# A change to a kernel

A Trainium2 kernel in Tile. Each change is traced through the code before it is run; then its result is given, and at the end why.

## The reference

~~~python
import jax, jax.numpy as jnp
from jax import lax
import numpy as np
D_MODEL = 1024
BATCH = 1
SEQ = 1024
DEPTH = 1
ATT_HEAD_DIM = 64
ATT_HEADS = (D_MODEL // 2) // ATT_HEAD_DIM
ATT_W = ATT_HEADS * ATT_HEAD_DIM
IDX_HEADS = 4
IDX_DIM = 64
TOPK_MAX = 256
Q_BLOCK = 128
HG_KDIM = 128
HG_VDIM = 128
HG_HEADS = (D_MODEL // 2) // HG_VDIM
HG_W = HG_HEADS * HG_VDIM
HG_CHUNK = 64
MIX_W = ATT_W + HG_W
D_FF = 4 * D_MODEL
ROPE_THETA = 10000.0
ALPHA = (2.0 * DEPTH) ** 0.25
BETA = (8.0 * DEPTH) ** -0.25
LN_EPS = 1e-5
RMS_EPS = 1e-6
SPLIT_SIZES = (ATT_W, ATT_W, ATT_W,
               IDX_HEADS * IDX_DIM, IDX_DIM, IDX_HEADS,
               HG_HEADS * HG_KDIM, HG_HEADS * HG_KDIM,
               HG_W, HG_W)
N_IN_COLS = sum(SPLIT_SIZES)
kernel_name = "hymba_dsa_hgrn2_deepnorm"
def _split_points():
    pts, acc = [], 0
    for s in SPLIT_SIZES[:-1]:
        acc += s
        pts.append(acc)
    return pts
def layer_norm(x, g, b):
    xf = x.astype(jnp.float32)
    mu = jnp.mean(xf, axis=-1, keepdims=True)
    var = jnp.mean(jnp.square(xf - mu), axis=-1, keepdims=True)
    y = (xf - mu) * lax.rsqrt(var + LN_EPS) * g.astype(jnp.float32) + b.astype(jnp.float32)
    return y.astype(x.dtype)
def rope(x, pos):
    half = x.shape[-1] // 2
    inv = jnp.power(ROPE_THETA, -jnp.arange(half, dtype=jnp.float32) / half)
    ang = pos[:, None] * inv[None, :]
    cos = jnp.cos(ang)[None, :, None, :]
    sin = jnp.sin(ang)[None, :, None, :]
    xf = x.astype(jnp.float32)
    x1, x2 = xf[..., :half], xf[..., half:]
    return jnp.concatenate([x1 * cos - x2 * sin, x2 * cos + x1 * sin], axis=-1).astype(x.dtype)
def dsa_attention(q, k, v, iq, ik, iw):
    B, S, H, D = q.shape
    topk = min(TOPK_MAX, S // 4)
    n_blocks = S // Q_BLOCK
    kpos = jnp.arange(S, dtype=jnp.int32)
    bidx = jnp.arange(B, dtype=jnp.int32)[:, None, None]
    scale = D ** -0.5
    def block(i):
        start = i * Q_BLOCK
        qb = lax.dynamic_slice_in_dim(q, start, Q_BLOCK, axis=1)
        iqb = lax.dynamic_slice_in_dim(iq, start, Q_BLOCK, axis=1)
        iwb = lax.dynamic_slice_in_dim(iw, start, Q_BLOCK, axis=1)
        qpos = start + jnp.arange(Q_BLOCK, dtype=jnp.int32)
        logits = jnp.einsum('bqhd,bsd->bqhs', iqb, ik).astype(jnp.float32)
        score = jnp.einsum('bqh,bqhs->bqs', iwb.astype(jnp.float32), jax.nn.relu(logits))
        causal = kpos[None, :] <= qpos[:, None]
        score = jnp.where(causal[None], score, -jnp.inf)
        _, idx = lax.top_k(score, topk)
        valid = idx <= qpos[None, :, None]
        ks = k[bidx, idx]
        vs = v[bidx, idx]
        s = jnp.einsum('bqhd,bqkhd->bhqk', qb, ks).astype(jnp.float32) * scale
        s = jnp.where(valid[:, None], s, -jnp.inf)
        p = jax.nn.softmax(s, axis=-1).astype(v.dtype)
        return jnp.einsum('bhqk,bqkhd->bqhd', p, vs)
    out = lax.map(block, jnp.arange(n_blocks, dtype=jnp.int32))
    return out.transpose(1, 0, 2, 3, 4).reshape(B, S, H * D)
def hgrn2(q, f_logit, inp, gate, lb, norm_g):
    B, S, Hh, K = q.shape
    V = inp.shape[-1]
    C = HG_CHUNK
    N = S // C
    f = lb[None, None] + (1.0 - lb[None, None]) * jax.nn.sigmoid(f_logit.astype(jnp.float32))
    logf = jnp.log(f)
    kk = 1.0 - f
    def chunks(a):
        return a.reshape(B, N, C, Hh, a.shape[-1]).transpose(1, 0, 3, 2, 4)
    qc, kc, vc, lc = chunks(q.astype(jnp.float32)), chunks(kk), chunks(inp.astype(jnp.float32)), chunks(logf)
    tri = jnp.arange(C)[:, None] >= jnp.arange(C)[None, :]
    def step(state, xs):
        qh, kh, vh, lh = xs
        b = jnp.cumsum(lh, axis=-2)
        o_inter = jnp.einsum('bhck,bhkv->bhcv', qh * jnp.exp(b), state)
        diff = b[:, :, :, None, :] - b[:, :, None, :, :]
        decay = jnp.exp(jnp.where(tri[None, None, :, :, None], diff, -jnp.inf))
        a = jnp.einsum('bhtk,bhtsk,bhsk->bhts', qh, decay, kh)
        o = o_inter + jnp.einsum('bhts,bhsv->bhtv', a, vh)
        b_last = b[:, :, -1:, :]
        new_state = jnp.exp(b_last[:, :, 0, :])[..., None] * state + \
            jnp.einsum('bhsk,bhsv->bhkv', kh * jnp.exp(b_last - b), vh)
        return new_state, o
    s0 = jnp.zeros((B, Hh, K, V), jnp.float32)
    _, o = lax.scan(step, s0, (qc, kc, vc, lc))
    o = o.transpose(1, 0, 3, 2, 4).reshape(B, S, Hh, V)
    o = o * lax.rsqrt(jnp.mean(jnp.square(o), axis=-1, keepdims=True) + RMS_EPS) * norm_g.astype(jnp.float32)
    o = o * jax.nn.silu(gate.astype(jnp.float32))
    return o.reshape(B, S, Hh * V).astype(inp.dtype)
def setup_inputs(seed: int = 0) -> dict:
    key = jax.random.key(seed)
    ks = jax.random.split(key, 12)
    f32 = jnp.float32
    x = jax.random.normal(ks[0], (BATCH, SEQ, D_MODEL), f32)
    w_in = jax.random.normal(ks[1], (DEPTH, D_MODEL, N_IN_COLS), f32) * D_MODEL ** -0.5
    w_o = jax.random.normal(ks[2], (DEPTH, MIX_W, D_MODEL), f32) * (MIX_W ** -0.5 * BETA)
    lb_logits = jax.random.normal(ks[3], (DEPTH + 1, HG_HEADS, HG_KDIM), f32) * 0.5
    hg_norm_g = 1.0 + 0.02 * jax.random.normal(ks[4], (DEPTH, HG_HEADS, HG_VDIM), f32)
    ln1_g = 1.0 + 0.02 * jax.random.normal(ks[5], (DEPTH, D_MODEL), f32)
    ln1_b = 0.02 * jax.random.normal(ks[6], (DEPTH, D_MODEL), f32)
    w_up = jax.random.normal(ks[7], (DEPTH, D_MODEL, D_FF), f32) * D_MODEL ** -0.5
    w_down = jax.random.normal(ks[8], (DEPTH, D_FF, D_MODEL), f32) * (D_FF ** -0.5 * BETA)
    ln2_g = 1.0 + 0.02 * jax.random.normal(ks[9], (DEPTH, D_MODEL), f32)
    ln2_b = 0.02 * jax.random.normal(ks[10], (DEPTH, D_MODEL), f32)
    return {"x": x, "w_in": w_in, "w_o": w_o, "lb_logits": lb_logits, "hg_norm_g": hg_norm_g,
            "ln1_g": ln1_g, "ln1_b": ln1_b, "w_up": w_up, "w_down": w_down,
            "ln2_g": ln2_g, "ln2_b": ln2_b}
def reference(x, w_in, w_o, lb_logits, hg_norm_g, ln1_g, ln1_b, w_up, w_down, ln2_g, ln2_b):
    B, S, _ = x.shape
    pos = jnp.arange(S, dtype=jnp.float32)
    lower_bounds = jnp.cumsum(jax.nn.softmax(lb_logits.astype(jnp.float32), axis=0), axis=0)
    idx_w_scale = (IDX_HEADS ** -0.5) * (IDX_DIM ** -0.5)
    for l in range(DEPTH):
        proj = x @ w_in[l]
        q, k, v, iq, ik, iw, hq, hf, hi, hg = jnp.split(proj, _split_points(), axis=-1)
        q = rope(q.reshape(B, S, ATT_HEADS, ATT_HEAD_DIM), pos)
        k = rope(k.reshape(B, S, ATT_HEADS, ATT_HEAD_DIM), pos)
        v = v.reshape(B, S, ATT_HEADS, ATT_HEAD_DIM)
        iq = rope(iq.reshape(B, S, IDX_HEADS, IDX_DIM), pos)
        ik = rope(ik.reshape(B, S, 1, IDX_DIM), pos)[:, :, 0, :]
        att = dsa_attention(q, k, v, iq, ik, iw * idx_w_scale)
        hgo = hgrn2(hq.reshape(B, S, HG_HEADS, HG_KDIM),
                    hf.reshape(B, S, HG_HEADS, HG_KDIM),
                    hi.reshape(B, S, HG_HEADS, HG_VDIM),
                    hg.reshape(B, S, HG_HEADS, HG_VDIM),
                    lower_bounds[l], hg_norm_g[l])
        mix = jnp.concatenate([att, hgo], axis=-1) @ w_o[l]
        x = layer_norm(ALPHA * x + mix, ln1_g[l], ln1_b[l])
        h = jnp.square(jax.nn.relu(x @ w_up[l])) @ w_down[l]
        x = layer_norm(ALPHA * x + h, ln2_g[l], ln2_b[l])
    return x
_drawn_inputs = setup_inputs
def setup_inputs(seed=0):
    import zlib
    import numpy as np
    out = dict(_drawn_inputs(seed))
    spreads = {}
    factors = {}
    for name, (base, spread) in spreads.items():
        noise = np.random.default_rng([zlib.crc32(name.encode()), seed]).standard_normal(out[name].shape)
        drawn = base * np.exp(spread * noise) if base else spread * noise
        out[name] = __import__('jax').numpy.asarray(drawn.astype(out[name].dtype))
    for name, factor in factors.items():
        out[name] = (out[name] * factor).astype(out[name].dtype)
    return out
~~~

## The kernel

This version passes the check below.

~~~python
from contextlib import ExitStack
import concourse.bass as bass
import concourse.tile as tile
from concourse import mybir
from concourse._compat import with_exitstack
F32 = mybir.dt.float32
F32R = mybir.dt.float32r
I32 = mybir.dt.int32
U8 = mybir.dt.uint8
F16 = mybir.dt.float16
AF = mybir.ActivationFunctionType
OP = mybir.AluOpType
AX = mybir.AxisListType
PSUM = bass.MemoryType.PSUM
DRAM = bass.MemoryType.DRAM
S = 1024
DM = 1024
P = 128
NT = S // P
NK = DM // P
H = 8
HD = 64
IH = 4
GH = 4
DFF = 4096
TOPK = 256
ALPHA = 2.0 ** 0.25
LN_EPS = 1e-5
RMS_EPS = 1e-6
NEG = -1.0e30
OUTCAST = -3.0e38
CQ, CK, CV, CI, CHQ, CHF, CHI, CHG = 0, 512, 1024, 1536, 1860, 2372, 2884, 3396
NI = 324
@with_exitstack
def layer(ctx, tc, x, w_in, w_o, lb_logits, hg_norm_g, ln1_g, ln1_b, w_up, w_down, ln2_g, ln2_b,
          rope_tab, ident_c, causal_c, level_c, out, probe=None):
    nc = tc.nc
    PE, ACT, DVE, POOL = nc.tensor, nc.scalar, nc.vector, nc.gpsimd
    def dma(dst, src):
        return nc.sync.dma_start(dst, src)
    def rows(ap, c0, c1, k0, nk):
        return ap[k0 * P:(k0 + nk) * P, c0:c1].rearrange("(a p) n -> p a n", p=P)
    def spread(ap, n):
        return bass.AP(tensor=ap.tensor, offset=ap.offset, ap=[[0, P], [1, n]])
    w_in, w_o, w_up, w_down, x = w_in[0], w_o[0], w_up[0], w_down[0], x[0]
    out = out[0]
    base = ctx.enter_context(tc.tile_pool(name="base", bufs=1))
    psum = ctx.enter_context(tc.tile_pool(name="psum", bufs=1, space=PSUM))
    dram = ctx.enter_context(tc.tile_pool(name="dram", bufs=1, space=DRAM))
    def bank(tag, bufs, shape=(P, 512), name="ps"):
        return psum.tile(list(shape), F32, name=name, tag=tag, bufs=bufs)
    def mm_bank(shape=(P, 512)):
        return bank("mm", 4, shape)
    def tr_bank(shape=(P, 4, P)):
        return bank("tr", 2, shape)
    def ou_bank(shape=(P, 512)):
        return bank("ou", 2, shape)
    ident = base.tile([P, P], F32, name="ident")
    dma(ident, ident_c)
    def xt_tile():
        return base.tile([P, 4, NK, P], F32R, name="xt", tag="xt", bufs=4)
    def split_out(hi, lo, src, eng=None):
        ACT.activation(hi, src, AF.Copy)
        (eng or DVE).tensor_tensor(lo, src, hi.bitcast(F32), op=OP.subtract)
    lo_count = [0]
    def weight(srcs, shape, pool_every=2):
        raw = base.tile([P] + shape, F32, name="wraw", tag="wraw", bufs=3)
        off = 0
        for s in srcs:
            n = s.shape[-1]
            if len(shape) == 2:
                dma(raw[:, :, off:off + n], s)
            else:
                dma(raw[:, off:off + n], s)
            off += n
        w = base.tile([P, 2] + shape, F32R, name="w", tag="w", bufs=5)
        lo_count[0] += 1
        split_out(w[:, 0], w[:, 1], raw, POOL if pool_every and lo_count[0] % pool_every == 0 else DVE)
        return w
    def mm3(ps, ah, al, bh, bl, first, last):
        PE.matmul(ps, ah, bh, start=first, stop=False)
        PE.matmul(ps, ah, bl, start=False, stop=False)
        PE.matmul(ps, al, bh, start=False, stop=last)
    es_s = ctx.enter_context(ExitStack())
    s_pool = es_s.enter_context(tc.tile_pool(name="s_pool", bufs=1))
    cs = s_pool.tile([P, NT, 3, 32], F32, name="cs")
    dma(cs, rope_tab)
    causal = s_pool.tile([P, 2 * P], F32, name="causal")
    dma(causal, causal_c)
    level = s_pool.tile([P, 7, P], U8, name="level")
    normg = s_pool.tile([P, 512], F32, name="normg")
    dma(normg, spread(hg_norm_g, 512))
    es_a0 = ctx.enter_context(ExitStack())
    XH = [xt_tile(), xt_tile()]
    XL = [xt_tile(), xt_tile()]
    score = [s_pool.tile([P, P * (3 + j)], F32, name=f"score{j}") for j in range(6)]
    a0 = es_a0.enter_context(tc.tile_pool(name="a0", bufs=1, reuse_waits="tile"))
    levelf = a0.tile([P, 7, P], F32, name="levelf")
    dma(levelf, level_c)
    DVE.tensor_copy(level, levelf)
    for t in range(NT):
        xn = a0.tile([P, DM], F32, name="xn", bufs=3)
        dma(xn, x[t * P:(t + 1) * P, :])
        for g in range(2):
            ps = tr_bank()
            for i in range(4):
                PE.transpose(ps[:, i], xn[:, (4 * g + i) * P:(4 * g + i + 1) * P], ident)
            split_out(XH[t // 4][:, t % 4, 4 * g:4 * g + 4, :], XL[t // 4][:, t % 4, 4 * g:4 * g + 4, :], ps)
    def natural(segs, evac):
        n = sum(b - a for a, b in segs)
        ws = [weight([rows(w_in, a, b, 2 * kp, 2) for a, b in segs], [2, n]) for kp in range(4)]
        for pr in range(4):
            ps = [mm_bank((P, n)) for _ in range(2)]
            for k in range(NK):
                w = ws[k // 2]
                for i in range(2):
                    t = 2 * pr + i
                    mm3(ps[i], XH[t // 4][:, t % 4, k, :], XL[t // 4][:, t % 4, k, :],
                        w[:, 0, k % 2, :], w[:, 1, k % 2, :], k == 0, k == NK - 1)
            for i in range(2):
                evac(2 * pr + i, ps[i])
            yield
    def transposed(segs, evac):
        ws = [weight([rows(w_in, a, b, 2 * kp, 2) for a, b in segs], [2, 512]) for kp in range(4)]
        for c in range(4):
            ps = [mm_bank() for _ in range(2)]
            for k in range(NK):
                w = ws[k // 2]
                sl = slice(c * P, (c + 1) * P)
                for i in range(2):
                    mm3(ps[i].rearrange("p (t n) -> p t n", t=4), w[:, 0, k % 2, sl], w[:, 1, k % 2, sl],
                        XH[i][:, :, k, :], XL[i][:, :, k, :], k == 0, k == NK - 1)
            for i in range(2):
                evac(c, i, ps[i])
            yield
    def rope(pool, ps, t, nh):
        pv = ps.rearrange("p (h b d) -> p h b d", h=nh, b=2)
        t1 = pool.tile([P, nh, 2, 32], F32, name="rope1", tag="rope1", bufs=2)
        t2 = pool.tile([P, nh, 2, 32], F32, name="rope2", tag="rope2", bufs=1)
        DVE.tensor_tensor(t1, pv, cs[:, t, 0:1, :].unsqueeze(1).to_broadcast([P, nh, 2, 32]), op=OP.mult)
        for b in range(2):
            DVE.tensor_tensor(t2[:, :, b, :], pv[:, :, 1 - b, :],
                              cs[:, t, 1 + b:2 + b, :].to_broadcast([P, nh, 32]), op=OP.mult)
        POOL.tensor_tensor(t1, t1, t2, op=OP.add)
        return t1.rearrange("p h b d -> p h (b d)")
    iqs = [a0.tile([P, 768], F32R, name=f"iqs{h}") for h in range(IH)]
    ikh = a0.tile([P, S], F32R, name="ikh")
    ikl = a0.tile([P, S], F32R, name="ikl")
    iw = a0.tile([P, NT, IH], F32, name="iw")
    def idx_evac(t, ps):
        r = rope(a0, ps[:, :320], t, 5)
        rr = a0.tile([P, 5, 2, HD], F32, name="ir", bufs=2)
        for i in range(2):
            POOL.tensor_copy(rr[:, :, i], r)
        rr = rr.rearrange("p h i d -> p h (i d)")
        ACT.activation(iw[:, t, :], ps[:, 320:324], AF.Copy, scale=0.0625)
        sl = slice(t * P, (t + 1) * P)
        tp = tr_bank((P, P))
        PE.transpose(tp, rr[:, 4], ident)
        split_out(ikh[:, sl], ikl[:, sl], tp)
        if t >= 2:
            sq = slice((t - 2) * P, (t - 1) * P)
            tp = tr_bank()
            for h in range(IH):
                PE.transpose(tp[:, h], rr[:, h], ident)
            for h in range(IH):
                ACT.activation(iqs[h][:, sq], tp[:, h], AF.Copy)
                DVE.tensor_tensor(iqs[h][64:, sq], tp[64:, h], iqs[h][64:, sq].bitcast(F32), op=OP.subtract)
    for _ in natural([(CI, CI + NI)], idx_evac):
        pass
    for j in range(6):
        t = j + 2
        W = P * (t + 1)
        for h in range(IH):
            for c0 in range(0, W, 512):
                n = min(512, W - c0)
                ps = mm_bank()
                PE.matmul(ps[:, :n], iqs[h][:, j * P:(j + 1) * P], ikh[:, c0:c0 + n], start=True, stop=False)
                PE.matmul(ps[:, :n], iqs[h][:, j * P:(j + 1) * P], ikl[:, c0:c0 + n], start=False, stop=True)
                sl = slice(c0, c0 + n)
                r = a0.tile([P, 512], F32, name="relu", bufs=3)
                ACT.activation(r[:, :n], ps[:, :n], AF.Relu)
                if h == 0:
                    DVE.tensor_scalar(score[j][:, sl], r[:, :n], iw[:, t, h:h + 1], None, op0=OP.mult)
                else:
                    DVE.scalar_tensor_tensor(score[j][:, sl], r[:, :n], iw[:, t, h:h + 1], score[j][:, sl],
                                             op0=OP.mult, op1=OP.add)
        POOL.affine_select(score[j][:, t * P:], score[j][:, t * P:], pattern=[[-1, P]], compare_op=OP.is_ge,
                           fill=OUTCAST, base=0, channel_multiplier=1)
    if probe and "score" in probe:
        for j in range(6):
            dma(probe["score"][j * P:(j + 1) * P, :P * (3 + j)], score[j])
    es_a0.close()
    es_h = ctx.enter_context(ExitStack())
    h_pool = es_h.enter_context(tc.tile_pool(name="h_pool", bufs=1, reuse_waits="tile"))
    HI = h_pool.tile([P, NT, 512], F32, name="HI")
    es_a1 = ctx.enter_context(ExitStack())
    a1 = es_a1.enter_context(tc.tile_pool(name="a1", bufs=1, reuse_waits="tile"))
    def topk():
        junk = s_pool.tile([P, S], F16, name="junk")
        pos = s_pool.tile([P, S], F16, name="pos")
        cnt = s_pool.tile([P, 6], F32, name="cnt")
        cur = s_pool.tile([P, 6], I32, name="cur")
        cand = s_pool.tile([P, 6], I32, name="cand")
        acc = s_pool.tile([P, 6], I32, name="acc")
        def count(thr, op):
            for j in range(6):
                W = P * (3 + j)
                DVE.tensor_scalar(junk[:, :W], score[j], 0.0 if thr is None else thr[:, j:j + 1], 0.0, op0=op,
                                  op1=OP.add, accum_out=cnt[:, j:j + 1])
        count(None, OP.is_ge)
        DVE.tensor_scalar(cur, cnt, float(TOPK), -1.0, op0=OP.is_lt, op1=OP.mult)
        yield
        for b in range(30, -1, -1):
            DVE.tensor_scalar(cand, cur, 1 << b, None, op0=OP.bitwise_xor)
            count(cand.bitcast(F32), OP.is_ge)
            DVE.tensor_scalar(acc, cnt, float(TOPK), None, op0=OP.is_ge)
            DVE.copy_predicated(cur, acc, cand)
            yield
        thr = cur.bitcast(F32)
        count(thr, OP.is_gt)
        DVE.tensor_scalar(cnt, cnt, -1.0, float(TOPK), op0=OP.mult, op1=OP.add)
        yield
        for j in range(6):
            W = P * (3 + j)
            eq = junk
            DVE.tensor_scalar(eq[:, :W], score[j], thr[:, j:j + 1], None, op0=OP.is_equal)
            DVE.tensor_tensor_scan(pos[:, :W], eq[:, :W], eq[:, :W], 0.0, op0=OP.add, op1=OP.max)
            yield
            DVE.scalar_tensor_tensor(eq[:, :W], pos[:, :W], cnt[:, j:j + 1], eq[:, :W], op0=OP.is_le, op1=OP.mult)
            DVE.scalar_tensor_tensor(score[j], score[j], thr[:, j:j + 1], eq[:, :W], op0=OP.is_gt, op1=OP.add)
            DVE.tensor_scalar(score[j], score[j], -1.0, -NEG, op0=OP.add, op1=OP.mult)
            yield
    lbs = h_pool.tile([P, 2, GH], F32, name="lbs")
    oml = h_pool.tile([P, GH], F32, name="oml")
    def lower_bound():
        raw = a1.tile([8, P], F32, name="lbraw")
        dma(raw, lb_logits.rearrange("r h k -> (r h) k"))
        ps = tr_bank((P, 8))
        PE.transpose(ps, raw, ident[:8, :8])
        e = a1.tile([P, 2, GH], F32, name="lbe")
        m = a1.tile([P, GH], F32, name="lbm")
        ACT.activation(e.rearrange("p r h -> p (r h)"), ps, AF.Copy)
        DVE.tensor_tensor(m, e[:, 0], e[:, 1], op=OP.max)
        DVE.tensor_tensor(e, e, m.unsqueeze(1).to_broadcast([P, 2, GH]), op=OP.subtract)
        ACT.activation(e, e, AF.Exp)
        DVE.tensor_tensor(m, e[:, 0], e[:, 1], op=OP.add)
        DVE.reciprocal(m, m)
        DVE.tensor_tensor(lbs[:, 0], e[:, 0], m, op=OP.mult)
        DVE.tensor_scalar(oml, lbs[:, 0], -1.0, 1.0, op0=OP.mult, op1=OP.add)
    lower_bound()
    def hi_evac(t, ps):
        ACT.activation(HI[:, t, :], ps, AF.Copy)
    hgp = {}
    def hgrn_evac(pair):
        def evac(c, half, ps):
            h = 2 * pair + c % 2
            if c < 2:
                q = a1.tile([P, 4, P], F32, name="hgq", bufs=5)
                ACT.activation(q.rearrange("p c n -> p (c n)"), ps, AF.Copy)
                hgp[h, half, "q"] = q
            else:
                f = a1.tile([P, 512], F32, name="hgf", bufs=3)
                ACT.activation(f, ps, AF.Sigmoid)
                POOL.tensor_scalar(f, f, oml[:, h:h + 1], lbs[:, 0, h:h + 1], op0=OP.mult, op1=OP.add)
                hgp[h, half, "f"] = f
        return evac
    state = {}
    def rms_scale(ss, n, eps):
        POOL.tensor_scalar(ss, ss, 1.0 / n, eps, op0=OP.mult, op1=OP.add)
        POOL.tensor_tensor(ss, ss, mhalf[:, :1].to_broadcast(list(ss.shape)), op=OP.pow)
    mhalf = base.tile([P, 1], F32, name="mhalf")
    POOL.memset(mhalf, -0.5)
    def hgrn_unit(h, half):
        q, f = hgp.pop((h, half, "q")), hgp.pop((h, half, "f"))
        kk = a1.tile([P, 4, P], F32, name="hgk", bufs=2)
        kf = kk.rearrange("p c n -> p (c n)")
        qf = q.rearrange("p c n -> p (c n)")
        tot = a1.tile([P, 512], F32, name="hgt", bufs=2)
        A = a1.tile([P, 4, P], F32, name="hgA", bufs=2)
        POOL.tensor_scalar(kf, f, -1.0, 1.0, op0=OP.mult, op1=OP.add)
        hs = slice(h * P, (h + 1) * P)
        lv = ou_bank((P, 4, P))
        for c in range(4):
            PE.matmul(lv[:, c], kk[:, c], q[:, c], start=True, stop=True)
        DVE.tensor_tensor(A, lv, ident.unsqueeze(1).to_broadcast([P, 4, P]), op=OP.mult)
        POOL.tensor_tensor(qf, qf, f, op=OP.mult)
        yield
        T, off = f, 0
        for li in range(7):
            m = 1 << li
            lv = ou_bank((P, 4, P))
            for c in range(4):
                PE.matmul(lv[:, c], kk[:, c], q[:, c], start=True, stop=True)
            DVE.copy_predicated(A, level[:, li:li + 1, :].to_broadcast([P, 4, P]), lv)
            nb = 256 // m
            T2 = T.rearrange("p (b two) -> p b two", two=2)
            qv = qf.rearrange("p (b two m) -> p b two m", two=2, m=m)
            kv = kf.rearrange("p (b two m) -> p b two m", two=2, m=m)
            POOL.tensor_tensor(qv[:, :, 1, :], qv[:, :, 1, :], T2[:, :, 0:1].to_broadcast([P, nb, m]), op=OP.mult)
            POOL.tensor_tensor(kv[:, :, 0, :], kv[:, :, 0, :], T2[:, :, 1:2].to_broadcast([P, nb, m]), op=OP.mult)
            Tn = tot[:, off:off + nb]
            POOL.tensor_tensor(Tn, T2[:, :, 0], T2[:, :, 1], op=OP.mult)
            T, off = Tn, off + nb
            yield
        tp = tr_bank()
        for c in range(4):
            PE.transpose(tp[:, c], kk[:, c], ident)
        kt = a1.tile([P, 4, P], F32, name="hgkt", bufs=2)
        ACT.activation(kt, tp, AF.Copy)
        U = ou_bank((P, 4, P))
        nu = 4 if half == 0 else 3
        for c in range(nu):
            PE.matmul(U[:, c], kt[:, c], HI[:, 4 * half + c, hs], start=True, stop=True)
        st = []
        for c in range(4):
            st.append(state.get(h))
            if c < nu:
                s = a1.tile([P, P], F32, name="hgst", bufs=9)
                if state.get(h) is None:
                    DVE.tensor_copy(s, U[:, c])
                else:
                    DVE.scalar_tensor_tensor(s, state[h], T[:, c:c + 1], U[:, c], op0=OP.mult, op1=OP.add)
                state[h] = s
        yield
        o = ou_bank((P, 4, P))
        for c in range(4):
            PE.matmul(o[:, c], A[:, c], HI[:, 4 * half + c, hs], start=True, stop=st[c] is None)
            if st[c] is not None:
                PE.matmul(o[:, c], q[:, c], st[c], start=False, stop=True)
        ss = a1.tile([P, 4], F32, name="hgss", bufs=2)
        for c in range(4):
            sq = a1.tile([P, P], F32, name="hgsq", bufs=2)
            ACT.activation(sq, o[:, c], AF.Square, accum_out=ss[:, c:c + 1])
        rms_scale(ss, P, RMS_EPS)
        for c in range(4):
            DVE.scalar_tensor_tensor(HI[:, 4 * half + c, hs], o[:, c], ss[:, c:c + 1], normg[:, hs],
                                     op0=OP.mult, op1=OP.mult)
        yield
    def hgrn(pair):
        for half in range(2):
            for u in range(2):
                yield from hgrn_unit(2 * pair + u, half)
    qd = dram.tile([S, 1024], F32, name="qd")
    kd = dram.tile([S, 1024], F32, name="kd")
    vd = dram.tile([S, 512], F32, name="vd")
    def qk_evac(dst):
        def evac(t, ps):
            r = rope(a1, ps, t, H)
            for i in range(2):
                dma(dst[t * P:(t + 1) * P].rearrange("p (h i d) -> p h i d", h=H, i=2)[:, :, i], r)
        return evac
    def v_evac(t, ps):
        r = a1.tile([P, 512], F32, name="vr", tag="rope1", bufs=2)
        ACT.activation(r, ps, AF.Copy)
        dma(vd[t * P:(t + 1) * P, :], r)
    def gate_evac(t, ps):
        g = a1.tile([P, 512], F32, name="gate", tag="rope1", bufs=2)
        ACT.activation(g, ps, AF.Sigmoid)
        DVE.tensor_tensor(g, g, ps, op=OP.mult)
        POOL.tensor_tensor(HI[:, t, :], HI[:, t, :], g, op=OP.mult)
    def step(gens, n=1):
        for g in gens:
            for _ in range(n):
                if next(g, StopIteration) is StopIteration:
                    break
    tk = topk()
    main = [natural([(CHI, CHI + 512)], hi_evac),
            transposed([(CHQ, CHQ + 256), (CHF, CHF + 256)], hgrn_evac(0)),
            transposed([(CHQ + 256, CHQ + 512), (CHF + 256, CHF + 512)], hgrn_evac(1)),
            natural([(CK, CK + 512)], qk_evac(kd)),
            natural([(CQ, CQ + 512)], qk_evac(qd)),
            natural([(CV, CV + 512)], v_evac)]
    side = [[], [], [hgrn(0)], [], [], []]
    g0 = g1 = iter(())
    for i, g in enumerate(main):
        if i == 2:
            g0 = hgrn(0)
        if i == 3:
            for _ in g0:
                pass
            g1 = hgrn(1)
        for _ in g:
            step([tk], 2)
            step([g0], 9)
            step([g1], 5)
    for _ in g1:
        pass
    for _ in tk:
        pass
    for _ in natural([(CHG, CHG + 512)], gate_evac):
        pass
    if probe and "hgo" in probe:
        for t in range(NT):
            dma(probe["hgo"][t * P:(t + 1) * P, :], HI[:, t, :])
    if probe and "bias" in probe:
        for j in range(6):
            dma(probe["bias"][j * P:(j + 1) * P, :P * (3 + j)], score[j])
    if probe and "v" in probe:
        for t in range(NT):
            pass
    es_a1.close()
    MH = [xt_tile(), xt_tile()]
    ML = [xt_tile(), xt_tile()]
    for t in range(NT):
        ps = tr_bank()
        for i in range(4):
            PE.transpose(ps[:, i], HI[:, t, i * P:(i + 1) * P], ident)
        split_out(MH[t // 4][:, t % 4, 4:, :], ML[t // 4][:, t % 4, 4:, :], ps)
    es_h.close()
    es_b = ctx.enter_context(ExitStack())
    bp = es_b.enter_context(tc.tile_pool(name="bp", bufs=1, reuse_waits="tile"))
    scale = HD ** -0.5
    VA = bp.tile([P, NT, 512], F32, name="VA")
    dma(VA, vd.rearrange("(t p) n -> p t n", p=P))
    for hp in range(4):
        att = bp.tile([P, NT, P], F32, name="att")
        for hh in range(2):
            h = 2 * hp + hh
            kn = bp.tile([P, NT, P], F32, name="kn")
            qn = bp.tile([P, NT, P], F32, name="qn")
            dma(kn, kd[:, h * P:(h + 1) * P].rearrange("(t p) n -> p t n", p=P))
            dma(qn, qd[:, h * P:(h + 1) * P].rearrange("(t p) n -> p t n", p=P))
            ks = base.tile([P, 2, S], F32R, name="ks", tag="w", bufs=5)
            qs = bp.tile([P, S], F32R, name="qs", bufs=2)
            for g in range(2):
                gs = slice(g * 512, (g + 1) * 512)
                tp = tr_bank()
                for i in range(4):
                    PE.transpose(tp[:, i], kn[:, 4 * g + i], ident)
                split_out(ks[:, 0, gs], ks[:, 1, gs], tp.rearrange("p a b -> p (a b)"))
                tp = tr_bank()
                for i in range(4):
                    PE.transpose(tp[:, i], qn[:, 4 * g + i], ident)
                tf = tp.rearrange("p a b -> p (a b)")
                ACT.activation(qs[:, gs], tf, AF.Copy)
                DVE.tensor_tensor(qs[64:, gs], tf[64:], qs[64:, gs].bitcast(F32), op=OP.subtract)
            sums = bp.tile([P, NT], F32, name="sums", bufs=2)
            o = ou_bank((P, NT, HD))
            for t in range(NT):
                W = P * (t + 1)
                mask = causal[:, P:] if t == 0 else causal if t == 1 else score[t - 2]
                pr = bp.tile([P, S], F32, name="pr", bufs=3)
                mx = bp.tile([P, 2], F32, name="mx", bufs=4)
                for ci, c0 in enumerate(range(0, W, 512)):
                    n = min(512, W - c0)
                    ps = mm_bank()
                    PE.matmul(ps[:, :n], qs[:, t * P:(t + 1) * P], ks[:, 0, c0:c0 + n], start=True, stop=False)
                    PE.matmul(ps[:, :n], qs[:, t * P:(t + 1) * P], ks[:, 1, c0:c0 + n], start=False, stop=True)
                    DVE.tensor_tensor_reduce(pr[:, c0:c0 + n], ps[:, :n], mask[:, c0:c0 + n], 1.0,
                                             -3.0e38 if ci == 0 else mx[:, 0:1], op0=OP.add, op1=OP.max,
                                             accum_out=mx[:, ci:ci + 1])
                nm = bp.tile([P, 1], F32, name="nm", bufs=4)
                POOL.tensor_scalar(nm, mx[:, (W - 1) // 512:(W - 1) // 512 + 1], -scale, None, op0=OP.mult)
                ACT.activation(pr[:, :W], pr[:, :W], AF.Exp, bias=nm, scale=scale, accum_out=sums[:, t:t + 1])
                pt = bp.tile([P, NT, P], F32, name="pt", bufs=2)
                for g in range(0, t + 1, 4):
                    n = min(4, t + 1 - g)
                    tp = tr_bank()
                    for i in range(n):
                        PE.transpose(tp[:, i], pr[:, (g + i) * P:(g + i + 1) * P], ident)
                    if (t + g // 4 + h) % 2:
                        ACT.activation(pt[:, g:g + n], tp[:, :n], AF.Copy)
                    else:
                        DVE.tensor_copy(pt[:, g:g + n], tp[:, :n])
                for g in range(t + 1):
                    PE.matmul(o[:, t], pt[:, g], VA[:, g, h * HD:(h + 1) * HD], start=g == 0, stop=g == t)
            DVE.reciprocal(sums, sums)
            DVE.tensor_tensor(att[:, :, hh * HD:(hh + 1) * HD], o, sums.unsqueeze(2).to_broadcast([P, NT, HD]),
                              op=OP.mult)
        if probe and "att" in probe:
            dma(probe["att"][:, hp * P:(hp + 1) * P].rearrange("(t p) n -> p t n", p=P), att)
        for g in range(2):
            tp = tr_bank()
            for i in range(4):
                PE.transpose(tp[:, i], att[:, 4 * g + i], ident)
            split_out(MH[g][:, :, hp, :], ML[g][:, :, hp, :], tp)
    es_b.close()
    es_s.close()
    fp = ctx.enter_context(tc.tile_pool(name="fp", bufs=1, reuse_waits="tile"))
    ACC = fp.tile([P, NT, DM], F32, name="ACC")
    def ln_consts(g, b):
        gt = fp.tile([P, DM], F32, name="lng")
        bt = fp.tile([P, DM], F32, name="lnb")
        dma(gt, spread(g, DM))
        dma(bt, spread(b, DM))
        return gt, bt
    def layer_norm(t, gb):
        st = fp.tile([P, 2, 6], F32, name="bst", bufs=2)
        mv = fp.tile([P, 2], F32, name="bmv", bufs=2)
        for i in range(2):
            DVE.bn_stats(st[:, i], ACC[:, t, i * 512:(i + 1) * 512])
        DVE.bn_aggr(mv, st)
        rms_scale(mv[:, 1:2], 1, LN_EPS)
        DVE.tensor_scalar(ACC[:, t], ACC[:, t], mv[:, 0:1], mv[:, 1:2], op0=OP.subtract, op1=OP.mult)
        DVE.tensor_tensor(ACC[:, t], ACC[:, t], gb[0], op=OP.mult)
        DVE.tensor_tensor(ACC[:, t], ACC[:, t], gb[1], op=OP.add)
    ln1 = ln_consts(ln1_g, ln1_b)
    NH, NL = [None] * 2, [None] * 2
    for half in range(2):
        cs_ = slice(half * 512, half * 512 + 512)
        ws = [weight([rows(w_o, half * 512, half * 512 + 512, 2 * kp, 2)], [2, 512]) for kp in range(4)]
        for prt in range(4):
            ps = [mm_bank() for _ in range(2)]
            for k in range(NK):
                for i in range(2):
                    t = 2 * prt + i
                    mm3(ps[i], MH[t // 4][:, t % 4, k, :], ML[t // 4][:, t % 4, k, :],
                        ws[k // 2][:, 0, k % 2, :], ws[k // 2][:, 1, k % 2, :], k == 0, k == NK - 1)
            for i in range(2):
                t = 2 * prt + i
                xr = fp.tile([P, 512], F32, name="xr", bufs=3)
                dma(xr, x[t * P:(t + 1) * P, cs_])
                DVE.scalar_tensor_tensor(ACC[:, t, cs_], xr, ALPHA, ps[i], op0=OP.mult, op1=OP.add)
                if half == 1:
                    layer_norm(t, ln1)
    for t in range(NT):
        if t % 4 == 0:
            NH[t // 4], NL[t // 4] = xt_tile(), xt_tile()
        for g in range(2):
            ps = tr_bank()
            for i in range(4):
                PE.transpose(ps[:, i], ACC[:, t, (4 * g + i) * P:(4 * g + i + 1) * P], ident)
            split_out(NH[t // 4][:, t % 4, 4 * g:4 * g + 4, :], NL[t // 4][:, t % 4, 4 * g:4 * g + 4, :], ps)
    if probe and "x1" in probe:
        for t in range(NT):
            dma(probe["x1"][t * P:(t + 1) * P, :], ACC[:, t])
    ln2 = ln_consts(ln2_g, ln2_b)
    ND = DFF // P
    CH = 2
    for c in range(ND // CH):
        wu = [weight([w_up[:, (c * CH + d) * P:(c * CH + d + 1) * P].rearrange("(a p) n -> p a n", p=P)], [NK, P])
              for d in range(CH)]
        wd = [weight([w_down[(c * CH + d) * P:(c * CH + d + 1) * P, :]], [DM]) for d in range(CH)]
        hh = {}
        for half in range(2):
            for d in range(CH):
                ps = ou_bank()
                for k in range(NK):
                    mm3(ps.rearrange("p (t n) -> p t n", t=4), wu[d][:, 0, k], wu[d][:, 1, k],
                        NH[half][:, :, k, :], NL[half][:, :, k, :], k == 0, k == NK - 1)
                r = fp.tile([P, 512], F32, name="r", bufs=2)
                ACT.activation(r, ps, AF.Relu)
                h2 = fp.tile([P, 512], F32, name="h2", bufs=2)
                POOL.tensor_tensor(h2, r, r, op=OP.mult)
                ht = fp.tile([P, 2, 512], F32R, name="ht", bufs=6)
                split_out(ht[:, 0], ht[:, 1], h2)
                hh[half, d] = ht
        for t in range(NT):
            for g in range(2):
                gs = slice(g * 512, (g + 1) * 512)
                ts = slice((t % 4) * P, (t % 4 + 1) * P)
                ps = mm_bank()
                for d in range(CH):
                    ht = hh[t // 4, d]
                    mm3(ps, ht[:, 0, ts], ht[:, 1, ts], wd[d][:, 0, gs], wd[d][:, 1, gs], d == 0, d == CH - 1)
                if c == 0:
                    DVE.scalar_tensor_tensor(ACC[:, t, gs], ACC[:, t, gs], ALPHA, ps, op0=OP.mult, op1=OP.add)
                else:
                    DVE.tensor_tensor(ACC[:, t, gs], ACC[:, t, gs], ps, op=OP.add)
            if c == ND // CH - 1:
                layer_norm(t, ln2)
                dma(out[t * P:(t + 1) * P, :], ACC[:, t])
_INS = ["x", "w_in", "w_o", "lb_logits", "hg_norm_g", "ln1_g", "ln1_b", "w_up", "w_down", "ln2_g", "ln2_b"]
def _tables():
    import numpy as np
    half = HD // 2
    inv = np.power(np.float32(10000.0), -np.arange(half, dtype=np.float32) / np.float32(half)).astype(np.float32)
    ang = (np.arange(S, dtype=np.float32)[:, None] * inv[None, :]).astype(np.float32)
    cos, sin = np.cos(ang).astype(np.float32), np.sin(ang).astype(np.float32)
    tab = np.stack([cos, -sin, sin], 1).reshape(NT, P, 3, half).transpose(1, 0, 2, 3)
    causal = np.zeros((P, 2 * P), np.float32)
    causal[:, P:] = np.where(np.arange(P)[None, :] <= np.arange(P)[:, None], 0.0, NEG)
    level = np.zeros((P, 7, P), np.float32)
    s, t = np.arange(P)[:, None], np.arange(P)[None, :]
    for i in range(7):
        m = 1 << i
        level[:, i] = (s // (2 * m) == t // (2 * m)) & ((s // m) % 2 == 0) & ((t // m) % 2 == 1)
    return {"rope_tab": np.ascontiguousarray(tab), "ident_c": np.eye(P, dtype=np.float32),
            "causal_c": causal, "level_c": level}
def kernel(**inputs):
    import numpy as np
    import concourse.bacc as bacc
    from concourse.bass_utils import run_bass_kernel_spmd
    nc = bacc.Bacc("TRN2", target_bir_lowering=False, num_devices=1)
    arrays, args = {}, []
    for name, a in [(n, inputs[n]) for n in _INS] + list(_tables().items()):
        a = np.ascontiguousarray(a)
        arrays[f"in_{name}_dram"] = a
        args.append(nc.dram_tensor(f"in_{name}_dram", a.shape, mybir.dt.from_np(a.dtype), kind="ExternalInput").ap())
    out = nc.dram_tensor("out_0_dram", (1, S, DM), F32, kind="ExternalOutput").ap()
    with tile.TileContext(nc) as tc:
        layer(tc, *args, out)
    r = run_bass_kernel_spmd(nc, [arrays], core_ids=[0])
    return r.results[0]["out_0_dram"]
~~~

## The check

Each version is built for the chip and then run in the instruction-level simulator with its race detector on. The run must end, and the outputs must be finite and agree with the reference within bounds. A version can fail by a data race, a semaphore race, a deadlock, NaN or inf, wrong values, a read of memory that it has not written, or a refusal by the build. The simulator fills memory that was never written with NaN and refuses most reads of bytes that still belong to an earlier tile. Tile gives a tile its slot at its first write; tiles of one tag take their slots in the order in which the code first writes them, while other ready work may be reordered; a deadlock over slots is found when the kernel is built.

## Change 1, to the kernel above

~~~diff
--- before.py
+++ after.py
@@ -7,6 +7,7 @@
 F32R = mybir.dt.float32r
 I32 = mybir.dt.int32
 U8 = mybir.dt.uint8
+I8 = mybir.dt.int8
 F16 = mybir.dt.float16
 AF = mybir.ActivationFunctionType
 OP = mybir.AluOpType
@@ -31,6 +32,7 @@
 OUTCAST = -3.0e38
 CQ, CK, CV, CI, CHQ, CHF, CHI, CHG = 0, 512, 1024, 1536, 1860, 2372, 2884, 3396
 NI = 324
+TC = {"schedule_with_timeline_sim": True}
 @with_exitstack
 def layer(ctx, tc, x, w_in, w_o, lb_logits, hg_norm_g, ln1_g, ln1_b, w_up, w_down, ln2_g, ln2_b,
           rope_tab, ident_c, causal_c, level_c, out, probe=None):
@@ -174,7 +176,7 @@
         for h in range(IH):
             for c0 in range(0, W, 512):
                 n = min(512, W - c0)
-                ps = mm_bank()
+                ps = ou_bank()
                 PE.matmul(ps[:, :n], iqs[h][:, j * P:(j + 1) * P], ikh[:, c0:c0 + n], start=True, stop=False)
                 PE.matmul(ps[:, :n], iqs[h][:, j * P:(j + 1) * P], ikl[:, c0:c0 + n], start=False, stop=True)
                 sl = slice(c0, c0 + n)
@@ -196,41 +198,91 @@
     HI = h_pool.tile([P, NT, 512], F32, name="HI")
     es_a1 = ctx.enter_context(ExitStack())
     a1 = es_a1.enter_context(tc.tile_pool(name="a1", bufs=1, reuse_waits="tile"))
-    def topk():
-        junk = s_pool.tile([P, S], F16, name="junk")
-        pos = s_pool.tile([P, S], F16, name="pos")
-        cnt = s_pool.tile([P, 6], F32, name="cnt")
-        cur = s_pool.tile([P, 6], I32, name="cur")
-        cand = s_pool.tile([P, 6], I32, name="cand")
-        acc = s_pool.tile([P, 6], I32, name="acc")
-        def count(thr, op):
-            for j in range(6):
-                W = P * (3 + j)
-                DVE.tensor_scalar(junk[:, :W], score[j], 0.0 if thr is None else thr[:, j:j + 1], 0.0, op0=op,
-                                  op1=OP.add, accum_out=cnt[:, j:j + 1])
-        count(None, OP.is_ge)
+    NB = 3
+    junk = s_pool.tile([P, S], U8, name="junk")
+    equal = s_pool.tile([P, S], F16, name="equal")
+    pos = s_pool.tile([P, S], F16, name="pos")
+    thr = s_pool.tile([P, 6], F32, name="thr")
+    rest = s_pool.tile([P, 6], F32, name="rest")
+    wide = [P * (3 + j) for j in range(6)]
+    def reach(j, at, op, res):
+        DVE.tensor_scalar(junk[:, :wide[j]], score[j], at, 0.0, op0=op, op1=OP.add, accum_out=res)
+    def topk_counts():
+        cnt = s_pool.tile([P, NB], F32, name="cnt")
+        cand = s_pool.tile([P, NB], I32, name="cand")
+        acc = s_pool.tile([P, NB], I32, name="acc")
+        cur = thr[:, :NB].bitcast(I32)
+        for j in range(NB):
+            reach(j, 0.0, OP.is_ge, cnt[:, j:j + 1])
         DVE.tensor_scalar(cur, cnt, float(TOPK), -1.0, op0=OP.is_lt, op1=OP.mult)
         yield
         for b in range(30, -1, -1):
             DVE.tensor_scalar(cand, cur, 1 << b, None, op0=OP.bitwise_xor)
-            count(cand.bitcast(F32), OP.is_ge)
+            for j in range(NB):
+                reach(j, cand[:, j:j + 1].bitcast(F32), OP.is_ge, cnt[:, j:j + 1])
             DVE.tensor_scalar(acc, cnt, float(TOPK), None, op0=OP.is_ge)
             DVE.copy_predicated(cur, acc, cand)
             yield
-        thr = cur.bitcast(F32)
-        count(thr, OP.is_gt)
-        DVE.tensor_scalar(cnt, cnt, -1.0, float(TOPK), op0=OP.mult, op1=OP.add)
+    def topk_signs():
+        n = 6 - NB
+        sjunk = s_pool.tile([P, S], I8, name="sjunk")
+        cnt = s_pool.tile([P, n], F32, name="scnt")
+        cand = s_pool.tile([P, n], I32, name="scand")
+        cur = s_pool.tile([P, n], I32, name="scur")
+        acc = s_pool.tile([P, n], I32, name="sacc")
+        need = s_pool.tile([P, n], F32, name="need")
+        for j in range(n):
+            DVE.memset(need[:, j:j + 1], float(2 * TOPK - wide[NB + j]))
+        def signs(bias):
+            for j in range(n):
+                ACT.activation(sjunk[:, :wide[NB + j]], score[NB + j], AF.Sign,
+                               bias=0.0 if bias is None else bias[:, j:j + 1], scale=1.0,
+                               accum_out=cnt[:, j:j + 1])
+        signs(None)
+        DVE.tensor_tensor(cnt, cnt, need, op=OP.is_lt)
+        DVE.tensor_scalar(cur, cnt, -1.0, None, op0=OP.mult)
+        DVE.tensor_scalar(cur, cur, -(1 << 31), None, op0=OP.bitwise_xor)
         yield
-        for j in range(6):
-            W = P * (3 + j)
-            eq = junk
-            DVE.tensor_scalar(eq[:, :W], score[j], thr[:, j:j + 1], None, op0=OP.is_equal)
-            DVE.tensor_tensor_scan(pos[:, :W], eq[:, :W], eq[:, :W], 0.0, op0=OP.add, op1=OP.max)
+        for b in range(30, -1, -1):
+            DVE.tensor_scalar(cand, cur, 1 << b, None, op0=OP.bitwise_xor)
+            signs(cand.bitcast(F32))
+            DVE.tensor_tensor(acc, cnt, need, op=OP.is_ge)
+            DVE.copy_predicated(cur, acc, cand)
             yield
-            DVE.scalar_tensor_tensor(eq[:, :W], pos[:, :W], cnt[:, j:j + 1], eq[:, :W], op0=OP.is_le, op1=OP.mult)
-            DVE.scalar_tensor_tensor(score[j], score[j], thr[:, j:j + 1], eq[:, :W], op0=OP.is_gt, op1=OP.add)
+        t = thr[:, NB:]
+        DVE.tensor_scalar(t.bitcast(I32), cur, -(1 << 31), None, op0=OP.bitwise_xor)
+        least = s_pool.tile([P, n], F32, name="least")
+        for j in range(n):
+            w = wide[NB + j]
+            reach(NB + j, t[:, j:j + 1], OP.is_gt, cnt[:, j:j + 1])
+            for c in range(0, w, 512):
+                hide = a1.tile([P, 512], F32, name="hide", tag="rope1", bufs=2)[:, :min(512, w - c)]
+                sc = score[NB + j][:, c:min(w, c + 512)]
+                DVE.tensor_scalar(hide, sc, t[:, j:j + 1], -OUTCAST, op0=OP.is_le, op1=OP.mult)
+                DVE.tensor_tensor_reduce(hide, hide, sc, 1.0, least[:, j:j + 1] if c else -OUTCAST, op0=OP.add,
+                                         op1=OP.min, accum_out=least[:, j:j + 1])
+            yield
+        DVE.tensor_scalar(acc, cnt, float(TOPK), None, op0=OP.is_ge)
+        DVE.copy_predicated(t, acc, least)
+        yield
+    def select(js):
+        for j in js:
+            w = wide[j]
+            reach(j, thr[:, j:j + 1], OP.is_gt, rest[:, j:j + 1])
+            DVE.tensor_scalar(rest[:, j:j + 1], rest[:, j:j + 1], -1.0, float(TOPK), op0=OP.mult, op1=OP.add)
+            DVE.tensor_scalar(equal[:, :w], score[j], thr[:, j:j + 1], None, op0=OP.is_equal)
+            DVE.tensor_tensor_scan(pos[:, :w], equal[:, :w], equal[:, :w], 0.0, op0=OP.add, op1=OP.max)
+            DVE.scalar_tensor_tensor(equal[:, :w], pos[:, :w], rest[:, j:j + 1], equal[:, :w], op0=OP.is_le,
+                                     op1=OP.mult)
+            DVE.scalar_tensor_tensor(score[j], score[j], thr[:, j:j + 1], equal[:, :w], op0=OP.is_gt, op1=OP.add)
             DVE.tensor_scalar(score[j], score[j], -1.0, -NEG, op0=OP.add, op1=OP.mult)
             yield
+    def topk_a():
+        yield from topk_counts()
+        yield from select(range(NB))
+    def topk_b():
+        yield from topk_signs()
+        yield from select(range(NB, 6))
     lbs = h_pool.tile([P, 2, GH], F32, name="lbs")
     oml = h_pool.tile([P, GH], F32, name="oml")
     def lower_bound():
@@ -359,37 +411,28 @@
         ACT.activation(g, ps, AF.Sigmoid)
         DVE.tensor_tensor(g, g, ps, op=OP.mult)
         POOL.tensor_tensor(HI[:, t, :], HI[:, t, :], g, op=OP.mult)
-    def step(gens, n=1):
-        for g in gens:
-            for _ in range(n):
-                if next(g, StopIteration) is StopIteration:
-                    break
-    tk = topk()
     main = [natural([(CHI, CHI + 512)], hi_evac),
             transposed([(CHQ, CHQ + 256), (CHF, CHF + 256)], hgrn_evac(0)),
+            natural([(CK, CK + 512)], qk_evac(kd)),
             transposed([(CHQ + 256, CHQ + 512), (CHF + 256, CHF + 512)], hgrn_evac(1)),
-            natural([(CK, CK + 512)], qk_evac(kd)),
             natural([(CQ, CQ + 512)], qk_evac(qd)),
-            natural([(CV, CV + 512)], v_evac)]
-    side = [[], [], [hgrn(0)], [], [], []]
-    g0 = g1 = iter(())
-    for i, g in enumerate(main):
-        if i == 2:
-            g0 = hgrn(0)
-        if i == 3:
-            for _ in g0:
-                pass
-            g1 = hgrn(1)
+            natural([(CV, CV + 512)], v_evac),
+            natural([(CHG, CHG + 512)], gate_evac)]
+    side = [[topk_a(), 0, 26, 35], [topk_b(), 0, 26, 39], [hgrn(0), 8, 16, 40], [hgrn(1), 16, 24, 40]]
+    at = 0
+    for g in main:
         for _ in g:
-            step([tk], 2)
-            step([g0], 9)
-            step([g1], 5)
-    for _ in g1:
-        pass
-    for _ in tk:
-        pass
-    for _ in natural([(CHG, CHG + 512)], gate_evac):
-        pass
+            at += 1
+            for s in side:
+                gen, a, b, n = s
+                if a < at <= b:
+                    for _ in range(n * (at - a) // (b - a) - n * (at - a - 1) // (b - a)):
+                        next(gen, None)
+            if at in (16, 24, 26):
+                for s in side:
+                    if s[2] == at:
+                        for _ in s[0]:
+                            pass
     if probe and "hgo" in probe:
         for t in range(NT):
             dma(probe["hgo"][t * P:(t + 1) * P, :], HI[:, t, :])
@@ -589,7 +632,7 @@
         arrays[f"in_{name}_dram"] = a
         args.append(nc.dram_tensor(f"in_{name}_dram", a.shape, mybir.dt.from_np(a.dtype), kind="ExternalInput").ap())
     out = nc.dram_tensor("out_0_dram", (1, S, DM), F32, kind="ExternalOutput").ap()
-    with tile.TileContext(nc) as tc:
+    with tile.TileContext(nc, **TC) as tc:
         layer(tc, *args, out)
     r = run_bass_kernel_spmd(nc, [arrays], core_ids=[0])
     return r.results[0]["out_0_dram"]
~~~

### Trace

**Step 1. The hunks.**
- `I8` and the dict `TC` are added; `TileContext(nc, **TC)` receives `schedule_with_timeline_sim`.
- The index-score matmuls take `ou_bank()` (tag "ou", 2 slots) instead of `mm_bank()` (4).
- `topk` is split. `topk_counts` covers score tiles j=0..2 on the Vector engine. `topk_signs` covers j=3..5 on the Scalar engine with `AF.Sign`. `select` does the final marking.
- New tiles in `s_pool` are `junk` (U8), `equal`, `pos`, `thr`, `rest`, `sjunk` (I8) and small columns. `hide` borrows tag "rope1" in `a1`.
- `main` is reordered, the gate projection joins it, and `side` drives the generators by trip number.

**Step 2. Space, in bytes per partition, during `a1`.**
- base: 512 + 65536 + 12288 + 40960 + 32 = 119328.
- `s_pool`: 7040 (cs, causal, level, normg) + 16896 (scores) + 6144 (junk 1024, equal 2048, pos 2048, sjunk 1024) + eleven small tiles at 32 = 30432.
- `h_pool`: 16384 + 64 = 16448.
- `a1`: 576 + hgq 10240 + hgf 6144 + hgk, hgt, hgA, hgkt 16384 + hgst 4608 + hgss 64 + hgsq 1024 + rope1 4096 + rope2 2048 = 45184.

The sum is 211392. The Trainium skill's SBUF page gives about 208 KiB usable, or 212992. It fits with about 1,400 bytes left. `hide` is [P, 512] F32, 2048 bytes, the same as the largest rope1 tile, so that tag does not grow.

**Step 3. PSUM.** Tags remain 4 + 2 + 2 banks. An `ou` slot in the score loop is released by the Relu that reads it, and nothing else holds "ou" there. This narrows overlap within the score loop.

**Step 4. The side schedule.** Each entry of `main` yields 4 trips, 28 in all.
- `hgrn(0)` runs for at=9..16 at 5 steps a trip, 40 in total. Its q and f tiles are made at trips 5..8, before it starts.
- Pair 1 is made at trips 13..16; `hgrn(1)` runs for 17..24.
- `topk_a` has 1+31+3=35 yields; `topk_b` has 1+31+3+1+3=39. Both are drained at 26.
- Gate evacuations start at trip 25, after HI's last hgrn write is issued at 24.

Could hgf (3 slots, four f tiles per pair) lock? The fourth f waits for unit (0,0), which needs only the first f and the first q. At trip 15 the fifth f comes after 30 steps, so three units have been issued. No cycle appears. `hide` first appears near trip 22; rope1 tiles queued behind it wait on top-k, which needs no data from them. That order is acyclic too.

**Step 5. `topk_counts`.** `cur` is `thr[:, :3]` viewed as I32, written before the first `cand`. The arithmetic is the old search on three columns. `junk` as U8 holds only 0 or 1, and the count goes to F32 `accum_out`. Nothing wrong here.

**Step 6. `topk_signs`, encoding.** Is the bias the negated threshold? `cnt < need` gives 1 or 0, times -1 gives -1 or 0; xor with the sign bit gives 0x7FFFFFFF or 0x80000000. At b=30 the candidates are 0x3FFFFFFF (+1.99…) and 0xC0000000 (-2.0). Thus ACT computes Sign(score - threshold), as the skill's ScalarE formula func(scale*in + bias) says. The bias is a [P,1] F32 column. `need` = 512 - W; the sum is pos - neg = 2pos + ties - W, so acceptance means pos + ties/2 >= 256. This is monotone in the threshold, so the bit search ends at the largest accepted float u.

**Step 7. What u is.** For an untied 256th value v, at u=v: pos=255, ties=1, 255.5 < 256, rejected. So u is the float just below v, with pos=256. The code then lifts `t` to the least score above u: `reach(..., OP.is_gt, cnt)` gives 256, `acc` is true, and `copy_predicated(t, acc, least)` replaces `t`. The replacement therefore happens on the ordinary row.

**Step 8. Is `least` right?** The lines are
`DVE.tensor_scalar(hide, sc, t[:, j:j + 1], -OUTCAST, op0=OP.is_le, op1=OP.mult)` and
`DVE.tensor_tensor_reduce(hide, hide, sc, 1.0, ..., op0=OP.add, op1=OP.min, ...)`.
Elements at or below `t` get +3.0e38 and then add their score.
- Ordinary small score, sc=-1.3: 3.0e38 - 1.3, still huge. Hidden.
- Score above `t`: 0 + sc. Kept.
- Future key: `affine_select` filled it with `OUTCAST` = -3.0e38. It is <= t, so `hide` is +3.0e38, and the sum is 3.0e38 - 3.0e38 = 0.0 exactly.

A masked key thus enters the minimum as 0.0 instead of being hidden.

**Step 9. Which rows suffer?** In tile j=3 (t=5, W=768), row p has 127-p outcasts, so rows 0..126 contain at least one, all in the second chunk (columns 640..767). Then `least` = min(v, 0). For v <= 0 it is still v. For v > 0 it becomes 0. Tiles j=4 and j=5 behave the same way.

With `t`=0, `select` computes `rest` = 256 - count(score > 0), which is at most 0 since v > 0 is the 256th value. No equal is taken, and every positive score is selected by `is_gt`. A row with 800 valid keys and 400 positive scores keeps 400 instead of 256. The index weights have mixed signs and 256 is well under half of 640..1024 keys, so v > 0 should hold on a large share of these rows.

**Step 10. Does anything later mend it?** `select` recounts with the bad `t` and only trims ties equal to `t`. The score tile then becomes the 0 / -1e30 mask, which attention adds directly. The extra keys receive weight in the softmax. Values stay finite, and no access is unordered, since tiles carry every dependency.

**Step 11. Remaining places.** The `thr` halves are written in disjoint columns before `select` reads them. `rest`, `equal` and `pos` are shared by two generators but each use is written first within one `select` trip, without a yield inside. `need` is written by memset before use. The builder's handling of the immediate `-(1 << 31)` and of the added context option is not shown; the Trainium skill does not say.

**Step 12. Weighing.** Space closes at 211392 bytes and slot order closes. The certain fault is the outcast cancelling to 0.0 in `least`, which lowers the threshold to 0 on rows of the last three query tiles whose 256th score is positive. The forecast is finite but wrong attention there, spreading to rows 640..1023 of the output. The remaining doubt is how wide the bounds are.

Verdict before the run: it gives wrong values (chance of passing: 10 in 100).

### Result

The version passed the check.

## Why change 1 passed

A near version gave wrong values:

~~~text
output 0 (1, 1024, 1024): relative error 1.095e-01 (under 2e-2 is asked for); farthest at (0, 702, 323): -0.49619075655937195 for 1.117821455001831
~~~

From that version to this one:

~~~diff
--- before.py
+++ after.py
@@ -33,4 +33,5 @@
 CQ, CK, CV, CI, CHQ, CHF, CHI, CHG = 0, 512, 1024, 1536, 1860, 2372, 2884, 3396
 NI = 324
+TC = {"schedule_with_timeline_sim": True}
 @with_exitstack
 def layer(ctx, tc, x, w_in, w_o, lb_logits, hg_norm_g, ln1_g, ln1_b, w_up, w_down, ln2_g, ln2_b,
@@ -272,5 +273,4 @@
             DVE.tensor_scalar(equal[:, :w], score[j], thr[:, j:j + 1], None, op0=OP.is_equal)
             DVE.tensor_tensor_scan(pos[:, :w], equal[:, :w], equal[:, :w], 0.0, op0=OP.add, op1=OP.max)
-            yield
             DVE.scalar_tensor_tensor(equal[:, :w], pos[:, :w], rest[:, j:j + 1], equal[:, :w], op0=OP.is_le,
                                      op1=OP.mult)
@@ -419,5 +419,5 @@
             natural([(CV, CV + 512)], v_evac),
             natural([(CHG, CHG + 512)], gate_evac)]
-    side = [[topk_a(), 0, 26, 38], [topk_b(), 0, 26, 42], [hgrn(0), 8, 16, 40], [hgrn(1), 16, 24, 40]]
+    side = [[topk_a(), 0, 26, 35], [topk_b(), 0, 26, 39], [hgrn(0), 8, 16, 40], [hgrn(1), 16, 24, 40]]
     at = 0
     for g in main:
@@ -633,5 +633,5 @@
         args.append(nc.dram_tensor(f"in_{name}_dram", a.shape, mybir.dt.from_np(a.dtype), kind="ExternalInput").ap())
     out = nc.dram_tensor("out_0_dram", (1, S, DM), F32, kind="ExternalOutput").ap()
-    with tile.TileContext(nc) as tc:
+    with tile.TileContext(nc, **TC) as tc:
         layer(tc, *args, out)
     r = run_bass_kernel_spmd(nc, [arrays], core_ids=[0])
~~~

The fragile place is `equal` and `pos`, single tiles used by both `topk_a()` and `topk_b()`. In this version `select` has no `yield` between `tensor_tensor_scan` and the last use of `equal`, so one `next` carries a whole j from write to use. Tile then orders the two generators' uses as the code issues them. `rest` has its own column per j, and `junk` is never read.

The near version yields after the scan. With `[topk_a(), 0, 26, 38]` and `[topk_b(), 0, 26, 42]`, trip 23 issues j=0's first half, then j=3's. Trip 24 issues j=0's second half and j=1's first half, which overwrites columns 0..511 of both tiles, then j=3's second half. Tile j=3 is rows 640..767, and the message's farthest element is row 702. A foreign `equal` of 1 where `is_gt` gives 1 would make the mask +1e30, likely the size of the error. In the old kernel the same `yield` was harmless, since only one generator used its `eq` (there `junk`) and `pos`.

The deciding order is read from the code: Tile preserves the traced order of conflicting accesses, not which generator meant a value. The smaller totals 35 and 39 only match the removed yields. The added `TC` was not run apart from them, but the clobbering follows from the issue order alone.

On a chip. No chip run of this version is shown, and a pass in the simulator leaves that open.

The trace in hindsight. Step 12 went wrong by calling the `least` fault certain and forecasting wrong values from it. The cancellation in step 8 is sound arithmetic: `OUTCAST` plus `-OUTCAST` is 0.0, and the passing version keeps those lines. Whether it bites rests on two unchecked assumptions.

Step 7 takes `AF.Sign` of 0 as 0; no printed page says so. Were it 1, the search would end on v itself, `acc` would be false and `least` unused. Step 9 guesses how many rows have v > 0, and no step sizes the effect: extra keys change an attention average that passes through `w_o` and is added to `ALPHA` times x before layer norm, against a bound whose 2e-2 only the message prints. Without such an estimate a failure could not be called certain. Which of the two explains the pass is not run.

Step 11 did name the protecting fact, "without a yield inside", but in passing, without running the interleaving. The space sum of step 2 stands.

To carry over. When interleaved generators use the same columns of a scratch tile, check that no `yield` lies between a write of those columns and their last use. Before forecasting wrong values from a masking slip, check that the branch is reached and estimate its effect on the final output.
